# A change to a kernel

A Trainium2 kernel in raw Bass. Each change is traced through the code before it is run; then its result is given, and at the end why.

## The inputs

From the reference program:

~~~python
D_MODEL = 1024
BATCH = 1
SEQ = 512
DEPTH = 1
PLE_DIM = 256
MIX_WIDTH = D_MODEL
ATTN_WIDTH = MIX_WIDTH // 2
CONV_WIDTH = MIX_WIDTH - ATTN_WIDTH
V_DIM = 64
NOPE_DIM = 64
ROPE_DIM = 32
N_ATTN_HEADS = ATTN_WIDTH // V_DIM
Q_RANK = D_MODEL // 4
KV_RANK = D_MODEL // 4
N_CONV_GROUPS = 8
CONV_K = 3
IN_COLS = Q_RANK + KV_RANK + ROPE_DIM + 3 * CONV_WIDTH
D_FF = ((8 * D_MODEL // 3 + 255) // 256) * 256
ROPE_THETA = 10000.0
Q_BLOCK = 128
EPS = 1e-6
DEPTH_2 = 2
CHUNK = 64
N_MIXERS = 2
RET_HEADS = 4
RET_DK = D_MODEL // RET_HEADS
RET_DV = 2 * RET_DK
RET_QK = RET_HEADS * RET_DK
RET_VW = RET_HEADS * RET_DV
ROPE_BASE = 10000.0
ATT_HEADS = 16
ATT_DH = D_MODEL // ATT_HEADS
PAST_CHUNKS = 8
BAND_PAST = PAST_CHUNKS * CHUNK
BAND = (PAST_CHUNKS + 1) * CHUNK
MAX_REL = 256
REL_TABLE = MAX_REL + CHUNK
D_FF_2 = 4 * D_MODEL
_drawn_inputs = setup_inputs
def setup_inputs(seed=0):
    out = dict(first_inputs(seed))
    for name, value in second_inputs(seed + 1).items():
        if name != "x":
            out[name + "_2"] = value
    return out
def setup_inputs(seed=0):
    import zlib
    import numpy as np
    out = dict(_drawn_inputs(seed))
    spreads = {}
    factors = {'ple_norm': 3.065,
     'mix_norm_g_2': 4.024,
     'ret_gn_g_2': 8.0,
     'att_rel_bias_2': 8.0,
     'mlp_norm_g_2': 3.259}
    for name, (base, spread) in spreads.items():
        noise = np.random.default_rng([zlib.crc32(name.encode()), seed]).standard_normal(out[name].shape)
        drawn = base * np.exp(spread * noise) if base else spread * noise
        out[name] = __import__('jax').numpy.asarray(drawn.astype(out[name].dtype))
    for name, factor in factors.items():
        out[name] = (out[name] * factor).astype(out[name].dtype)
    return out
~~~

## The kernel

This version passes the check below. Parts that the changes do not touch are left out, as marked.

~~~python
from contextlib import ExitStack
import concourse.bass as bass
from concourse import mybir
F32 = mybir.dt.float32
F32R = mybir.dt.float32r
I32 = mybir.dt.int32
ALU = mybir.AluOpType
ACT = mybir.ActivationFunctionType
P = 128
S = 512
D = 1024
KD = D // P
CH = 2048
# ... lines 14 to 33 left out
H2 = 16
DH = 64
REL_TABLE = 320
EXT = 640
# ... lines 38 to 51 left out
        self.upto = [sum(groups[:j]) for j in range(len(groups) + 1)]
        self.pair = ((self.groups + 1) // 2, self.groups // 2)
# ... lines 54 to 61 left out
    def chunk(self, j, i=0):
        return Chunk(self, j, i)
    def group(self, pos, i=0):
        return Group(self, pos, i)
class Chunk:
    def __init__(self, ph, j, i):
        self.slot = (ph.chunk0 + j) % 2
# ... lines 69 to 78 left out
class Group:
    def __init__(self, ph, pos, i):
        self.pair = pos % 2
        self.done = ph.group0 + pos + 1 + i * ph.groups
        self.empty = (ph.pair0[self.pair] + pos // 2) * 2 + i * (2 * ph.pair[self.pair])
        self.virgin = isinstance(self.empty, int) and self.empty == 0
    def bank(self, m):
        return 2 * self.pair + m
# ... lines 87 to 89 left out
UKV = Phase(MIX, [4])
UQ = Phase(UKV, [4])
WOUT = Phase(UQ, [1] * 4)
PROJ = Phase(WOUT, [4])
FFN = Phase(PROJ, [1] * 12, 2)
FFN_LAST = Phase(FFN, [1] * 10)
# ... lines 96 to 106 stand in the diff
N_CHUNKS = MLP_B.chunk0 + MLP_B.chunks * MLP_B.iters
class Norm:
    def __init__(self, prev, n, split):
        self.n, self.split = n, split
        self.index = prev.index + 1 if prev else 0
# ... lines 112 to 128 left out
SEMAPHORES = """x_in0 x_in1 p_in rows0_in rows_in pos_in ident_in freq_in kr_in mask_in ext_in ext_out bias_in0
 bias_in1 bias_in2 bias_in3 decay_in ret_tab_in krep_done out_done raw_ready0 raw_ready1 w_hi_ready w_lo_ready group_done
# ... lines 131 to 135 left out
 post_x o_zero ffn_hi ffn_lo ple_x ple_xhi ple_xlo ple_n ple_e
 ret_part ret_tmp ret_qk_hi ret_qk_lo ret_v_hi ret_s ret_sd ret_s_hi ret_s_lo ret_pv ret_o ret_sum
 ret_mean ret_d ret_sq ret_acc ret_var ret_ln ret_rstd ret_ys ret_gate ret_y ret_y_hi ret_y_lo
# ... lines 139 to 145 stand in the diff
        s = {name: ctx.enter_context(nc.semaphore(name)) for name in SEMAPHORES}
        raw_ready = [s["raw_ready0"], s["raw_ready1"]]
        pair_free = [s["pair_free0"], s["pair_free1"]]
# ... lines 149 to 151 left out
        probs_t = nc.alloc_sbuf_tensor_at("probs_t", (P, 8, S), F32R, offset=o_at)
        hn_hi = sb("hn_hi", [P, KD, S], F32R)
        hn_lo = sb("hn_lo", [P, KD, S], F32R)
        hid_at = nc.sbuf_base
        hid_hi = sb("hid_hi", [P, 16, S], F32R)
        hid_lo = sb("hid_lo", [P, 16, S], F32R)
# ... lines 158 to 160 left out
        w_hi = sb("w_hi", [P, 2, CH], F32R)
        w_lo = sb("w_lo", [P, 2, CH], F32R)
        scr = sb("scr", [P, 6, S])
        tab = sb("tab", [P, 2, S])
        aux = sb("aux", [P, 4, S])
# ... lines 166 to 169 left out
        ext = sb("ext", [H2, EXT])
# ... lines 171 to 175 left out
        ps = ctx.enter_context(nc.psum_tensor("ps", [P, 8, S], F32))
# ... lines 177 to 186 left out
        def ukv_parts():
            slot = UKV.chunk0 % 2
# ... lines 189 to 193 left out
        def uq_parts():
            slot = UQ.chunk0 % 2
# ... lines 196 to 218 left out
        class Attention:
            def __init__(self, heads):
                self.heads = heads
            def first(self, h):
                return h == 0
            def rows(self, h):
# ... lines 225 to 245 left out
        EARLY, LATE = (3, 2, 0), (1,)
# ... lines 247 to 254 left out
        class Pair:
            def __init__(self, p):
                self.p, self.group, self.half = p, p // 2, p % 2
                self.slot = 8 * (self.group % 2)
            def rows(self, b):
                return slice(64 * b, 64 * b + 64)
            def qk(self, b):
                q, k, r = self.slot + self.half, self.slot + 2 + self.half, self.rows(b)
                return [(hid_hi[r, q, :], hid_hi[r, k, :]), (hid_hi[r, q, :], hid_lo[r, k, :]),
                        (hid_lo[r, q, :], hid_hi[r, k, :])]
            def v_both(self, b, j):
# ... lines 266 to 274 stand in the diff
                at = b * 1280 + S_OFF[t]
                return sflat[:, at:at + 128 * (t + 1)]
            def score_ps(self, b, t):
                bank, at = {3: ((4, 7), 0), 1: ((4, 7), 0), 2: ((5, 6), 0), 0: ((5, 6), 384)}[t]
                return ps[:, bank[b], at:at + 128 * (t + 1)]
            def trans_ps(self, b, j):
                bank, at = {0: ((4, 7), 0), 1: ((5, 4), 0), 3: ((5, 4), 384), 2: ((6, 6), 256 * b)}[j]
# ... lines 282 to 287 stand in the diff
        def ret_score(j):
            b, at = {0: (4, 0), 1: (5, 0), 3: (5, 384), 2: (6, 0)}[j]
            return ps[:, b, at:at + 512 - 128 * j]
# ... lines 291 to 294 left out
        def _(sp):
            def load(c, src, k):
                if not c.early:
                    sp.wait_ge(s["w_lo_ready"], c.number - 1)
                cols = src.shape[-1]
                dst = raw[:, c.slot, 0:k * cols].rearrange("p (k c) -> p k c", k=k)
                sp.dma_start(dst, src).then_inc(raw_ready[c.slot], 16)
            w_in = T["w_in"][0].rearrange("(k p) c -> p k c", p=P)
            xt = o_buf[:, :, :].rearrange("p (t h) s -> p t (h s)", t=4)
            sp.dma_start(ident[:, :], T["c_ident"]).then_inc(s["ident_in"], 16)
            name, n = GAIN_ROWS[0]
            sp.dma_start(aux[0:n, 1, 0:P], gain_rows(name)).then_inc(s["rows0_in"], 16)
            load(MIX.chunk(0), w_in[:, :, 0:256], KD)
            for half in range(2):
                at = slice(half * 512, half * 512 + 512)
                for t in range(4):
                    sp.dma_start(xt[:, t, at], T["x"][0, t * P:(t + 1) * P, at]).then_inc(s[f"x_in{half}"], 16)
            load(MIX.chunk(1), w_in[:, :, 256:512], KD)
            for name, n in GAIN_ROWS[1:]:
                at = GAIN_AT[name]
                sp.dma_start(aux[at:at + n, 1, 0:P], gain_rows(name)).then_inc(s["rows_in"], 16)
            for half in range(2):
                for n, part in enumerate((1, 2, 0)):
                    at = CONV0 + part * CONV + half * 256
                    load(MIX.chunk(2 + 3 * half + n), w_in[:, :, at:at + 256], KD)
                    if half == 0 and n == 1:
                        sp.wait_ge(s["gains_t"], 2)
                        sp.dma_start(aux[:, 1, :], T["c_causal"]).then_inc(s["mask_in"], 16)
# ... lines 323 to 327 left out
            sp.wait_ge(s["conv_out"], 4)
# ... lines 329 to 333 left out
            sp.dma_start(tab[:, :, :], T["c_ret_rope"]).then_inc(s["ret_tab_in"], 16)
# ... lines 335 to 368 left out
            def load_mlp(ph, layer):
                w1 = T["mlp_w1_2"][layer].rearrange("(k p) (g m c) -> g m p k c", p=P, m=4, c=256)
                w2 = T["mlp_w2_2"][layer].rearrange("(g k p) (m c) -> g m p k c", p=P, k=8, c=256)
                with sp.Fori(0, MLP_GROUPS) as i:
# ... lines 373 to 377 left out
            a_in = T["att_w_in_2"][0].rearrange("(k p) (t g c) -> t g p k c", p=P, t=3, c=256)
            a_out = T["att_w_out_2"][0].rearrange("(g k p) c -> g p k c", p=P, k=2)
            def load_bias(n):
# ... lines 381 to 398 stand in the diff
            for half in range(2):
                sp.wait_ge(s["fin_copied"], 4 * half + 4)
                cols = slice(half * D // 2, half * D // 2 + D // 2)
                sp.dma_start(out[0, :, cols].rearrange("(t p) c -> p t c", p=P), xt[:, :, cols])\
                    .then_inc(s["out_done"], 16)
            sp.wait_ge(s["out_done"], 32)
        @block.gpsimd
        def _(pool):
# ... lines 407 to 417 left out
            pool.dma_start(ext[:, 255:255 + REL_TABLE], T["att_rel_bias_2"][0]).then_inc(s["ext_in"], 16)
            def lo(number, slot):
# ... lines 420 to 434 left out
            first = WOUT.chunk0 + 1
# ... lines 436 to 442 left out
        def _(pe):
            def chunk_ready(c):
                pe.wait_ge(s["w_lo_ready"], c.number + 1)
            def three(o, hi, lo, rhs_hi, rhs_lo, start, stop):
                pe.matmul(o, hi, rhs_hi, start=start, stop=False, skip_group_check=True)
                pe.matmul(o, hi, rhs_lo, start=False, stop=False, skip_group_check=True)
                return pe.matmul(o, lo, rhs_hi, start=False, stop=stop, skip_group_check=True)
            def group_empty(g):
                if not g.virgin:
                    pe.wait_ge(pair_free[g.pair], g.empty)
            def product(c, g, kt, cols, m0, act_hi, act_lo, act_wait=None, ks=None, start=True, stop=True):
                hi = w_hi[:, c.slot, 0:kt * cols].rearrange("p (k c) -> p k c", k=kt)
                lo = w_lo[:, c.slot, 0:kt * cols].rearrange("p (k c) -> p k c", k=kt)
                ks = ks or range(kt)
                if start:
                    group_empty(g)
                for k in ks:
                    if act_wait is not None:
                        act_wait(k)
                    for m in range(2):
                        at = slice((m0 + m) * P, (m0 + m) * P + P)
                        ins = three(ps[:, g.bank(m), :], hi[:, k, at], lo[:, k, at],
                                    act_hi[:, k, :], act_lo[:, k, :], start and k == ks[0], stop and k == ks[-1])
                if stop:
                    ins.then_inc(s["group_done"], 1)
            def normed(norm):
                return lambda k: pe.wait_ge(s["norm_lo"], norm.out0 + k + 1)
            def stat(norm):
                pe.wait_ge(s["norm_acc"], norm.acc0 + norm.n - 1)
                if norm.index:
                    pe.wait_ge(s["norm_ln"], norm.index)
                pe.matmul(ps[:, 7, :], ones[:, :], ssq, start=True, stop=True).then_inc(s["norm_stat"], 1)
# ... lines 475 to 479 left out
            def stat_at(norm, at):
                return lambda k: stat(norm) if k == at else None
# ... lines 482 to 484 left out
            pe.transpose(ps[:, 6, 0:n0], aux[0:n0, 1, 0:P], ident[0:n0, 0:n0]).then_inc(s["gains_t"], 1)
# ... lines 486 to 526 left out
            hi = w_hi[:, c.slot, :].rearrange("p (k t c) -> p k t c", k=2, t=2)
            lo = w_lo[:, c.slot, :].rearrange("p (k t c) -> p k t c", k=2, t=2)
            pe.wait_ge(s["norm_lo"], N_KV.out0 + 2)
            for n in range(2):
# ... lines 531 to 537 left out
                ins.then_inc(s["group_done"], 1)
            for n in range(2):
# ... lines 540 to 546 left out
                ins.then_inc(s["group_done"], 1)
            c = UQ.chunk(0)
            chunk_ready(c)
            hi = w_hi[:, c.slot, :].rearrange("p (k c) -> p k c", k=2)
            lo = w_lo[:, c.slot, :].rearrange("p (k c) -> p k c", k=2)
# ... lines 552 to 608 left out
            for m in range(2):
# ... lines 610 to 615 left out
                product(WOUT.chunk(m), WOUT.group(m), KD, 256, 0, hn_hi, hn_lo, conv_wait, range(4, 8), stop=False)
# ... lines 617 to 657 left out
            def token_major(c, g, halfway=None):
                hi = w_hi[:, c.slot, :].rearrange("p (k c) -> p k c", k=KD)
                lo = w_lo[:, c.slot, :].rearrange("p (k c) -> p k c", k=KD)
# ... lines 661 to 669 left out
                ins.then_inc(s["group_done"], 1)
# ... lines 671 to 679 left out
            def head(h, first=False):
# ... lines 681 to 708 left out
                for n in (4, 5):
                    chunk_ready(RET.chunk(n, h))
                    product(RET.chunk(n, h), RET.group(n, h), KD, 256, 0, hn_hi, hn_lo,
                            sum_hook(h) if n == 4 else None)
                for n in range(4):
# ... lines 714 to 716 left out
                    product(c, RET.group(6 + n, h), 4, 512, 2 * (n % 2), hid_hi[:, 12:16, :],
                            hid_lo[:, 12:16, :],
                            (lambda k: pe.wait_ge(s["ret_y_lo"], h * 4 + k + 1)) if n == 0 else None)
            head(0, first=True)
            with pe.Fori(1, RH) as h:
                head(h)
            def mlp(ph, norm, base):
# ... lines 724 to 733 stand in the diff
                                (lambda k: pe.wait_ge(s["mlp_lo"], base + i * 8 + k + 1)) if m == 0 else None)
                body(0, first=True)
                with pe.Fori(1, MLP_GROUPS) as i:
                    body(i)
            mlp(MLP_A, N_MLPA, 0)
            def pair_scores(p, tiles):
                a = PAIRS[p]
                if tiles is EARLY and a.half == 0:
                    pe.wait_ge(s["att_in_lo"], a.group * 4 + 4)
                for t in tiles:
                    if tiles is LATE:
# ... lines 745 to 747 left out
                    elif p and t == 2:
                        pe.wait_ge(s["two_o"], 2 * p)
# ... lines 750 to 777 left out
            def token_quarter(c, g, t):
                hi = w_hi[:, c.slot, :].rearrange("p (k c) -> p k c", k=KD)
                lo = w_lo[:, c.slot, :].rearrange("p (k c) -> p k c", k=KD)
# ... lines 781 to 783 left out
                at = slice(t * P, t * P + P)
                for k in range(KD):
                    ins = three(o, hn_hi[:, k, at], hn_lo[:, k, at], hi[:, k, :], lo[:, k, :], k == 0, k == KD - 1)
                if t == 3:
                    ins.then_inc(s["group_done"], 1)
            def att_quarter(j, n):
                kind, four = ATT_ORDER[j]
                c, g = ATT.chunk(j), ATT.group(ATT.upto[j])
                if n == 0:
                    chunk_ready(c)
                if kind == "v":
                    token_quarter(c, g, n)
# ... lines 796 to 803 stand in the diff
            product(ATT.chunk(0), ATT.group(0), KD, 256, 0, hn_hi, hn_lo, normed(N_ATT))
            stat_columns(N_ATT)
            stat(N_ATT)
            chunk_ready(ATT.chunk(1))
            product(ATT.chunk(1), ATT.group(1), KD, 256, 0, hn_hi, hn_lo)
            for quarter in range(ATT_QUARTERS):
                p, phase = pair_at(quarter)
                if 0 <= p < ATT_PAIRS:
                    if phase == 0:
                        pair_scores(p, EARLY)
                    if phase == 1:
                        pair_scores(p, LATE)
# ... lines 816 to 831 left out
        def _(act):
            def split(c):
                act.wait_ge(raw_ready[c.slot], c.loads)
                if not c.early:
                    act.wait_ge(s["group_done"], c.two_before)
                act.activation(w_hi[:, c.slot, :], raw[:, c.slot, :], ACT.Copy).then_inc(s["w_hi_ready"], 1)
            def group_ready(g):
                act.wait_ge(s["group_done"], g.done)
            def copy_out(g, m, dst, func=ACT.Copy):
                act.activation(dst, ps[:, g.bank(m), :], func).then_inc(pair_free[g.pair], 1)
            def square(norm, t, src, into=sq):
                if t == 0:
                    if norm.index:
                        act.wait_ge(s["norm_stat"], norm.index)
# ... lines 846 to 851 left out
            def rsqrt_columns(nth, dim):
# ... lines 853 to 856 left out
                act.activation(r_col[:, 0:4], r_col[:, 0:4], ACT.Exp, scale=-0.5).then_inc(s["col_r"], 1)
            def rsqrt(norm, dim, r=r_bc):
                act.wait_ge(s["norm_stat"], norm.index + 1)
                act.activation(r, ps[:, 7, :], ACT.Ln, scale=1.0 / dim, bias=eps[:, 0:1])\
                    .then_inc(s["norm_ln"], 1)
                act.wait_ge(s["norm_ln"], norm.index + 1)
                act.activation(r, r, ACT.Exp, scale=-0.5).then_inc(s["norm_r"], 1)
            def hi_tile(norm, t, dst):
                act.wait_ge(s["norm_tmp"], norm.out0 - N_MIX.split + t + 1)
                act.activation(dst, tmp[:, t % 2, :], ACT.Copy).then_inc(s["norm_hi"], 1)
            def gained_hi(norm, t, at):
                act.activation(hn_hi[:, t, :], x[:, t, :], ACT.Copy, scale=gain(*at)).then_inc(s["norm_hi"], 1)
# ... lines 869 to 880 left out
            act.activation(gains[:, 0:n0], ps[:, 6, 0:n0], ACT.Copy).then_inc(s["gains_ready"], 1)
# ... lines 882 to 884 left out
            for f in range(KD):
                act.wait_ge(s["x_t"], f + 1)
                act.activation(x[:, f, :], ps[:, 4 + f % 4, :], ACT.Copy).then_inc(s["x_copied"], 1)
# ... lines 888 to 896 left out
            act.activation(kr_dst[:, :, 64:128], kr_raw, ACT.Copy).then_inc(s["kr_hi"], 1)
# ... lines 898 to 900 left out
            act.activation(gains[:, n0:], ps[:, 6, n0:N_GAINS], ACT.Copy).then_inc(s["gains_ready"], 1)
# ... lines 902 to 907 left out
            act.activation(tab[:, 1, :], aux[:, 2, :], ACT.Sin).then_inc(s["sin_done"], 1)
            act.activation(tab[:, 0, :], aux[:, 2, :], ACT.Sin, scale=0.5).then_inc(s["sin_done"], 1)
# ... lines 910 to 923 left out
            act.activation(hid_hi[64:96, 4, :], aux[64:96, 0, :], ACT.Copy).then_inc(s["krope_hi"], 1)
# ... lines 925 to 931 left out
            for c, parts in ((UKV.chunk(0), ukv_parts()), (UQ.chunk(0), uq_parts())):
                act.wait_ge(raw_ready[c.slot], c.loads)
                act.wait_ge(s["group_done"], c.two_before)
# ... lines 935 to 955 left out
            for r in range(2):
                act.wait_ge(s["q_rope"], r + 1)
                act.activation(hid_hi[:, 2 + r, :], tmp[:, r, :], ACT.Copy).then_inc(s["qr_hi"], 1)
            for h in range(H1):
                g = UQ.group(2 + h // 4)
                group_ready(g)
                act.activation(hn_hi[0:NOPE, h, :], ps[64 * (h % 2):64 * (h % 2) + 64, g.bank(h % 4 // 2), :],
                               ACT.Copy).then_inc(s["q_nope_hi"], 1)
# ... lines 964 to 971 left out
            def prob_hi(a, h):
                if not a.first(h):
                    act.wait_ge(s["att_pv"], h)
                for j, done in K_ORDER:
                    act.wait_ge(s["att_t"], h * 4 + done)
                    act.activation(a.pt(0, j), a.trans_ps(j), ACT.Copy).then_inc(s["att_hi"], 1)
            def empty_out(a, h):
                act.wait_ge(s["att_pv"], h + 1)
                act.activation(o_buf[a.rows(h), h // 2, :], a.out_ps(h), ACT.Copy).then_inc(s["att_o"], 1)
# ... lines 981 to 1004 left out
            for m, following in enumerate((WOUT.chunk(2), WOUT.chunk(3), PROJ.chunk(0), None)):
# ... lines 1006 to 1013 left out
                if m == 1:
                    for f in range(2):
                        act.wait_ge(s["p_t"], f + 1)
                        act.activation(hid_hi[:, f, :], ps[:, 4 + f, :], ACT.Copy).then_inc(s["p_hi"], 1)
            copy_e(0)
            rsqrt(N_POST, D)
            split(FFN.chunk(0))
            copy_e(1)
            for t in range(KD):
# ... lines 1023 to 1026 left out
                if t in (1, 3):
                    copy_e(2 + t // 2)
                if t == 4:
# ... lines 1030 to 1035 stand in the diff
                    if ph is FFN and j == 0:
                        if not first:
                            act.preload_act_table_set("natural_log_exp_and_others")
                        if first:
# ... lines 1040 to 1047 stand in the diff
                    for m in range(2):
                        act.wait_ge(pair_free[gate.pair], gate.freed(m))
                        act.activation(sq[:, m, :], sq[:, m, :], ACT.Silu).then_inc(s["ffn_silu"], 1)
                    if j or not first:
                        split(ph.chunk(2 * j + 2, i))
                    group_ready(up)
                    split(ph.chunk(2 * j + 3, i))
# ... lines 1055 to 1060 stand in the diff
                    split(FFN.chunk(10 + m, i))
                    if i == 0:
                        for t in (2 * m, 2 * m + 1):
                            square(N_PLE, t, e_buf[:, t, :], aux[:, 0:2, :])
            gate_up(FFN_LAST, 0, 16, 3)
            act.preload_act_table_set("natural_log_exp_and_others")
            for m in range(4):
                g = FFN_LAST.group(6 + m)
                group_ready(g)
# ... lines 1070 to 1076 left out
            for t in range(KD):
                act.wait_ge(s["ple_x"], 2 * t + 2)
                act.activation(hn_hi[:, t, :], x[:, t, :], ACT.Copy).then_inc(s["ple_xhi"], 1)
# ... lines 1080 to 1101 left out
            act.dma_start(aux[:, :, :], T["c_decay"]).then_inc(s["decay_in"], 16)
            act.preload_act_table_set("natural_log_exp_and_others")
            def tokens_hi(g, slot, sem):
                group_ready(g)
                for t in range(4):
                    half = slice((t % 2) * 256, (t % 2) * 256 + 256)
                    act.activation(hid_hi[:, slot + t // 2, half], ps[:, g.bank(t // 2), half], ACT.Copy,
                                   scale=r_col[:, t:t + 1]).then_inc(sem, 1)
            def head(h, first=False):
# ... lines 1111 to 1133 left out
                for d in range(4):
                    act.wait_ge(s["ret_pv"], h * 4 + d + 1)
                    act.activation(o_buf[:, d, :], ps[:, 4 + d, :], ACT.Copy).then_inc(s["ret_o"], 1)
# ... lines 1137 to 1147 left out
                act.activation(rstd[:, :], rstd[:, :], ACT.Exp, scale=-0.5).then_inc(s["ret_rstd"], 1)
                act.preload_act_table_set("silu_and_others")
                for n in range(2):
# ... lines 1151 to 1158 left out
                    for t in (2 * n, 2 * n + 1):
                        act.wait_ge(s["ret_y"], h * 4 + t + 1)
                        act.activation(hid_hi[:, 12 + t, :], o_buf[:, t, :], ACT.Copy).then_inc(s["ret_y_hi"], 1)
# ... lines 1162 to 1164 left out
            head(0, first=True)
            with act.Fori(1, RH) as h:
                head(h)
# ... lines 1168 to 1178 stand in the diff
                            act.wait_ge(pair_free[g.pair], g.freed(t))
                            act.activation(tmp[:, t, :], sq[:, t, :], ACT.Square).then_inc(s["mlp_sq"], 1)
                        for t in range(2):
                            act.wait_ge(s["mlp_sq"], base + i * 8 + 2 * m + t + 1)
                            act.activation(hid_hi[:, 2 * m + t, :], tmp[:, t, :], ACT.Copy)\
# ... lines 1184 to 1187 left out
                up(0, first=True)
# ... lines 1189 to 1209 left out
            def take(j):
                kind, four = ATT_ORDER[j]
                g, slot = ATT.group(ATT.upto[j]), 8 * (four % 2)
                if kind == "v":
                    group_ready(g)
                    for t in range(4):
                        at = slice((t % 2) * 256, (t % 2) * 256 + 256)
                        act.activation(token_parts(four, t)[0], ps[:, g.bank(t // 2), at].rearrange("p (h c) -> p h c", h=4),
                                       ACT.Copy, scale=r_col[:, t:t + 1]).then_inc(s["att_in_hi"], 1)
                elif kind != "o":
                    for m in range(2):
                        act.wait_ge(pair_free[g.pair], g.freed(m))
                        act.activation(hid_hi[:, slot + 2 * "qk".index(kind) + m, :], att_tmp[m], ACT.Copy)\
                            .then_inc(s["att_in_hi"], 1)
# ... lines 1224 to 1231 left out
            def pair_exps(p, b):
                a = PAIRS[p]
                act.wait_ge(s["two_nmx"], 2 * p + b + 1)
                for t in range(4):
                    col = slice(4 * b + t, 4 * b + t + 1)
                    act.activation(a.score_sb(b, t), a.score_sb(b, t), ACT.Exp, bias=nmx[:, col],
                                   accum_out=sm[:, col]).then_inc(s["two_exp"], 1)
            def pair_prob_hi(p, b):
                if p or b:
                    act.wait_ge(s["two_pv"], 2 * p + b)
                for j, done in T_ORDER[b]:
                    act.wait_ge(s["two_t"], 8 * p + 4 * b + done)
# ... lines 1244 to 1282 stand in the diff
            for f in range(KD):
                act.wait_ge(s["fin_t"], f + 1)
                dst = o_buf[:, :, :].rearrange("p (t h) s -> p t (h s)", t=4)[:, :, f * P:(f + 1) * P]
                act.activation(dst, ps[:, f, :].rearrange("p (t c) -> p t c", t=4), ACT.Copy)\
                    .then_inc(s["fin_copied"], 1)
        @block.vector
        def _(dve):
# ... lines 1290 to 1297 left out
            def low(norm, name, src, base, slot):
                hi_ap, lo_ap = base
                dve.wait_ge(s["norm_r"], norm.index + 1)
# ... lines 1301 to 1311 left out
            def gained_lo(norm, t, at):
                dve.wait_ge(s["norm_hi"], norm.out0 + t + 1)
                dve.scalar_tensor_tensor(hn_lo[:, t, :], x[:, t, :], gain(*at), hn_hi[:, t, :].bitcast(F32),
                                         ALU.mult, ALU.subtract).then_inc(s["norm_lo"], 1)
# ... lines 1316 to 1319 left out
            def tokens_lo(g, slot, sem, before):
# ... lines 1321 to 1328 left out
            def scaled(g, m, dst, r=r_bc):
                dve.tensor_tensor(dst, ps[:, g.bank(m), :], r, ALU.mult).then_inc(pair_free[g.pair], 1)
            def group_ready(g):
                dve.wait_ge(s["group_done"], g.done)
            def add_to(g, m, dst):
                dve.tensor_tensor(dst, ps[:, g.bank(m), :], dst, ALU.add).then_inc(pair_free[g.pair], 1)
# ... lines 1335 to 1368 left out
            dve.wait_ge(s["norm_r"], N_MIX.index + 1)
# ... lines 1370 to 1377 left out
            dve.memset(ext[:, 0:255], 0.0).then_inc(s["ext_built"], 1)
            dve.memset(ext[:, 255 + REL_TABLE:], 0.0).then_inc(s["ext_built"], 1)
# ... lines 1380 to 1389 left out
            dve.tensor_tensor(aux[64:96, 0, :], ps[0:32, 4, :], tab[0:32, 0, :], ALU.mult).then_inc(s["krope"], 1)
# ... lines 1391 to 1409 left out
            dve.tensor_tensor(hid_lo[64:96, 4, :], aux[64:96, 0, :], hid_hi[64:96, 4, :].bitcast(F32),
                              ALU.subtract).then_inc(s["krope_lo"], 1)
            for half in range(2):
# ... lines 1413 to 1427 left out
                done = half * 6
                for tap in range(3):
                    for m in range(2):
# ... lines 1431 to 1434 left out
                        else:
                            dve.wait_ge(s["conv"], done + 2 * tap + m - 1)
# ... lines 1437 to 1487 left out
            def masked_scores(a, h):
# ... lines 1489 to 1495 left out
                four = slice(4 * (h % 2), 4 * (h % 2) + 4)
                dve.tensor_scalar(nmx[:, four], mx[:, four], -1.0, None, ALU.mult).then_inc(s["att_nmx"], 1)
            def probabilities(a, h):
                four = slice(4 * (h % 2), 4 * (h % 2) + 4)
# ... lines 1500 to 1552 left out
            def ffn(ph, i, g_hid, kt, next_norm=None):
                for j in range(kt // 2):
                    gate, up = ph.group(2 * j, i), ph.group(2 * j + 1, i)
                    done = g_hid + 2 * j
# ... lines 1557 to 1725 left out
            def mlp(ph, norm, base, next_norm, next_gain):
                dve.wait_ge(s["norm_r"], norm.index + 1)
# ... lines 1728 to 1756 left out
            for h in range(4):
                dve.memset(aux[0:64, h, 448:512], MASKED).then_inc(s["mask_set"], 1)
            mlp(MLP_A, N_MLPA, 0, N_ATT, ("mix_norm_g_2", 8))
            dve.wait_ge(s["norm_r"], N_ATT.index + 1)
            def scale(j):
                kind, four = ATT_ORDER[j]
                if kind in "qk":
                    g = ATT.group(ATT.upto[j])
                    group_ready(g)
                    before = four * 4 + 2 * "qk".index(kind)
                    if before:
                        dve.wait_ge(s["att_in_lo"], before)
                    for m in range(2):
                        dve.scalar_tensor_tensor(att_tmp[m], ps[:, g.bank(m), :],
                                                 DH ** -0.5 if kind == "q" else 1.0, r_bc, ALU.mult, ALU.mult)\
                            .then_inc(pair_free[g.pair], 1)
            def take(j):
                kind, four = ATT_ORDER[j]
                slot = 8 * (four % 2)
                if kind == "v":
                    g = ATT.group(ATT.upto[j])
                    for t in range(4):
                        at = slice((t % 2) * 256, (t % 2) * 256 + 256)
                        hi_part, lo_part = token_parts(four, t)
                        dve.wait_ge(s["att_in_hi"], four * 8 + 4 + t // 2 * 2 + 2)
                        ins = dve.scalar_tensor_tensor(lo_part, ps[:, g.bank(t // 2), at].rearrange("p (h c) -> p h c", h=4),
                                                       r_col[:, t:t + 1], hi_part.bitcast(F32), ALU.mult, ALU.subtract)
                        if t % 2:
                            ins.then_inc(pair_free[g.pair], 1)
                elif kind != "o":
                    at = 2 * "qk".index(kind)
                    for m in range(2):
                        dve.wait_ge(s["att_in_hi"], four * 8 + at + m + 1)
                        dve.tensor_tensor(hid_lo[:, slot + at + m, :], att_tmp[m],
                                          hid_hi[:, slot + at + m, :].bitcast(F32), ALU.subtract)\
                            .then_inc(s["att_in_lo"], 1)
            def add_out(j, parts):
                if ATT_ORDER[j][0] == "o":
                    for n in parts:
                        g = ATT.group(ATT.upto[j] + n)
                        group_ready(g)
                        for m in range(2):
                            add_to(g, m, x[:, 2 * n + m, :])
# ... lines 1800 to 1802 left out
            def pair_masked(p, tiles):
                a = PAIRS[p]
                if tiles is EARLY:
                    for b in range(2):
                        dve.wait_ge(s[f"bias_in{2 * a.half + b}"], a.group * 32 + 32)
                for t in tiles:
                    for b in range(2):
                        dve.wait_ge(s["two_s"], 8 * p + MASK_AT[t, b])
                        col = 4 * b + t
                        dve.tensor_tensor_reduce(a.score_sb(b, t), a.score_ps(b, t), a.bias(b, t), 1.0, FMIN, ALU.add,
                                                 ALU.max, mx[:, col:col + 1]).then_inc(s["two_mx"], 1)
            def pair_negated(p, b):
                dve.wait_ge(s["two_mx"], 8 * p + MASK_AT[1, b])
                four = slice(4 * b, 4 * b + 4)
                dve.tensor_scalar(nmx[:, four], mx[:, four], -1.0, None, ALU.mult).then_inc(s["two_nmx"], 1)
            def pair_probabilities(p, b):
                four = slice(4 * b, 4 * b + 4)
                dve.wait_ge(s["two_exp"], 8 * p + 4 * b + 4)
                dve.reciprocal(rs[:, four], sm[:, four]).then_inc(s["two_rs"], 1)
                dve.wait_ge(s["two_rs"], 2 * p + b + 1)
                for t in range(4):
                    col = 4 * b + t
                    score = PAIRS[p].score_sb(b, t)
                    dve.tensor_scalar(score, score, rs[:, col:col + 1], None, ALU.mult).then_inc(s["two_p"], 1)
            def pair_prob_lo(p, b):
                a = PAIRS[p]
                for j, done in T_ORDER[b]:
                    dve.wait_ge(s["two_hi"], 8 * p + 4 * b + done)
                    dve.tensor_tensor(a.pt(1, j), a.trans_ps(b, j), a.pt(0, j).bitcast(F32), ALU.subtract)\
                        .then_inc(s["two_lo"], 1)
            def pair_sum(p, b):
                here = PAIRS[p].rows(b)
                dve.wait_ge(s["two_shift"], 2 * p + b + 1)
                if b == 0 and p:
                    dve.wait_ge(s["two_ohi"], p)
                dve.tensor_tensor(o_sum[here, :], PAIRS[p].out_ps(b)[here, :], o_shift[here, :], ALU.add)\
                    .then_inc(s["two_o"], 1)
# ... lines 1840 to 1878 stand in the diff
                    for t in (2 * n - 2, 2 * n - 1):
                        gained_lo(N_MLPB, t, ("mlp_norm_g_2", 8 + t))
            for t in (6, 7):
                gained_lo(N_MLPB, t, ("mlp_norm_g_2", 8 + t))
            all_sums(N_MLPB)
            mlp(MLP_B, N_MLPB, MLP_GROUPS * 8, N_FINAL, None)
            dve.wait_ge(s["norm_r"], N_FINAL.index + 1)
# ... lines 1886 to 1896 left out
    half = ROPE // 2
# ... lines 1898 to 1911 left out
def kernel(**inputs):
# ... lines 1913 to 1920 left out
    for name, value in given.items():
        a = _np.ascontiguousarray(value)
        arrays[f"in_{name}"] = a
        tensors[name] = nc.dram_tensor(f"in_{name}", a.shape, _mybir.dt.from_np(a.dtype),
                                       kind="ExternalInput").ap()
# ... lines 1926 to 1929 left out
~~~

## The check

Each version is built for the chip and then run in the instruction-level simulator with its race detector on. The run must end, and the outputs must be finite and agree with the reference within bounds. A version can fail by a data race, a semaphore race, a deadlock, NaN or inf, wrong values, a read of memory that it has not written, or a refusal by the build. The simulator fills memory that was never written with NaN and refuses most reads of bytes that still belong to an earlier tile. The race detector takes semaphore waits and drains, with what follows from them, as order. Queue order serves between TensorE's matmuls and transposes, except in the row-tile case below; on another engine it does not order a compute instruction's write after an earlier compute instruction's read, whatever the distance. It also counts as data races, when nothing orders them, two engines on one PSUM bank and 32-partition quadrant, reads included; two matmuls from different row tiles of one tiling mode into one bank and quadrant; and two Pool instructions in which different Q7 cores both read or both write the same 16 partitions, the cores being counted from each operand's start partition. A wait on an engine's compute instruction covers its earlier compute instructions. Most reads of SBUF or PSUM bytes last written under another tensor's name are refused, padding included.

## Change 1, to the kernel above

~~~diff
--- before.py
+++ after.py
@@ -96,11 +96,12 @@
 GATE = Phase(FFN_LAST, [1] * 4)
 RET = Phase(GATE, [1, 1, 1, 1, 1, 1, 2, 2], RH)
 MLP_A = Phase(RET, [1] * 8, MLP_GROUPS)
-ATT_ORDER = [(kind, g) for kind, g in zip("qkvqkvqkvoqkvooo", (0, 0, 0, 1, 1, 1, 2, 2, 2, 0, 3, 3, 3, 1, 2, 3))]
+ATT_ORDER = [(kind, g) for kind, g in zip("qkvqkvqkvqkvoooo", (0, 0, 0, 1, 1, 1, 2, 2, 2, 3, 3, 3, 0, 1, 2, 3))]
 ATT = Phase(MLP_A, [4 if kind == "o" else 1 for kind, _ in ATT_ORDER])
 ATT_PAIRS = H2 // 2
+BIAS_AFTER = (6, 8, 9, 11, 12, 14)
 ATT_QUARTERS = 4 * (len(ATT_ORDER) - 2)
-ATT_FIRST, ATT_EVERY = 5, 6
+ATT_FIRST, ATT_EVERY = 3, 6
 def pair_at(quarter):
     return divmod(quarter - ATT_FIRST, ATT_EVERY) if quarter >= ATT_FIRST else (-1, -1)
 MLP_B = Phase(ATT, [1] * 8, MLP_GROUPS)
@@ -139,7 +140,7 @@
  two_s two_mx two_nmx two_exp two_rs two_p two_t two_hi two_lo two_pv two_shift two_o two_ohi two_olo
  mlp_sq mlp_hi mlp_lo att_in_hi att_in_lo tab_scaled ffn_silu ffn_part fin_tmp fin_t fin_copied""".split()
 def build(nc, T, out):
-    ext_rows = nc.dram_tensor("ext_rows", (H2, P, EXT), F32, kind="Internal").ap()
+    ext_rows = nc.dram_tensor("ext_rows", (H2, 64, EXT), F32, kind="Internal").ap()
     with ExitStack() as ctx:
         def sb(name, shape, dt=F32):
             return ctx.enter_context(nc.sbuf_tensor(name, shape, dt))
@@ -266,9 +267,14 @@
                 at = (2 * self.half + b) * P
                 return token_values(self.group, j)[:, at:at + P]
             def pt(self, lo, j):
-                return probs_t[:, 4 * lo + j, 0:512 - 128 * j]
-            def out(self, ap):
-                return ap[:, self.slot + 6 + self.half, :]
+                at = 1280 * lo + (0, 512, 896, 1152)[j]
+                return probs_flat[:, at:at + 512 - 128 * j]
+            def out(self, lo):
+                if self.group < 2:
+                    return (hid_hi, hid_lo)[lo][:, self.slot + 6 + self.half, :]
+                if self.p == 4:
+                    return probs_t[:, 5 + lo, :]
+                return (hn_hi, hn_lo)[lo][:, self.p - 5, :]
             def bias(self, b, t):
                 return aux[:, 2 * self.half + b, 512 - 128 * (t + 1):]
             def score_sb(self, b, t):
@@ -282,6 +288,7 @@
                 return ps[:, bank[b], at:at + 512 - 128 * j]
             def out_ps(self, b):
                 return ps[:, 5 + b, :]
+        probs_flat = probs_t[:, :, :].rearrange("p a b -> p (a b)")
         PAIRS = [Pair(p) for p in range(ATT_PAIRS)]
         att_tmp = (rstd[:, :], att_tmp1[:, :])
         o_sum, o_shift = tab[:, 0, :], tab[:, 1, :]
@@ -381,18 +388,18 @@
                 if n >= 4:
                     sp.wait_ge(s["two_mx"], 8 * ((n - 4) // 2) + 8)
                 for q0, width in ((0, 448), (64, 512)):
-                    rows = ext_rows[n].rearrange("q e -> (q e)")[0:P * (EXT - 1)].rearrange("(q e) -> q e", e=EXT - 1)
-                    sp.dma_start(aux[q0:q0 + 64, n % 4, 0:width], rows[q0:q0 + 64, 127:127 + width])\
+                    rows = ext_rows[n].rearrange("q e -> (q e)")[0:64 * (EXT - 1)].rearrange("(q e) -> q e", e=EXT - 1)
+                    sp.dma_start(aux[q0:q0 + 64, n % 4, 0:width], rows[:, 127 - q0:127 - q0 + width])\
                         .then_inc(s[f"bias_in{n % 4}"], 16)
             for j, (kind, g) in enumerate(ATT_ORDER):
                 load(ATT.chunk(j), a_out[g] if kind == "o" else a_in["qkv".index(kind), g], 2 if kind == "o" else KD)
                 if j == 1:
-                    sp.wait_ge(s["ext_out"], 16)
+                    sp.wait_ge(s["ext_out"], H2 * 16)
                     sp.wait_ge(s["mask_set"], 4)
                     for n in range(4):
                         load_bias(n)
-                if j in (6, 8, 9, 11, 12, 14):
-                    pair = 2 + (6, 8, 9, 11, 12, 14).index(j)
+                if j in BIAS_AFTER:
+                    pair = 2 + BIAS_AFTER.index(j)
                     load_bias(2 * pair)
                     load_bias(2 * pair + 1)
             load_mlp(MLP_B, 1)
@@ -724,10 +731,9 @@
                 def body(i, first=False):
                     for m in range(4):
                         chunk_ready(ph.chunk(m, i))
+                        waits = {0: normed(norm), 1: stat_at(norm, 3)}
                         product(ph.chunk(m, i), ph.group(m, i), KD, 256, 0, hn_hi, hn_lo,
-                                normed(norm) if first and m == 0 else None)
-                        if first and m == 0:
-                            stat(norm)
+                                waits.get(m) if first else None)
                     for m in range(4):
                         chunk_ready(ph.chunk(4 + m, i))
                         product(ph.chunk(4 + m, i), ph.group(4 + m, i), 8, 256, 0, hid_hi, hid_lo,
@@ -796,8 +802,15 @@
                 elif kind == "o":
                     if n == 0:
                         pe.wait_ge(s["two_olo"], 2 * four + 2)
-                    out = slice(8 * (four % 2) + 6, 8 * (four % 2) + 8)
-                    product(c, ATT.group(ATT.upto[j] + n), 2, 1024, 2 * n, hid_hi[:, out, :], hid_lo[:, out, :])
+                    g = ATT.group(ATT.upto[j] + n)
+                    hi, lo = (ap[:, c.slot, :].rearrange("p (k c) -> p k c", k=2) for ap in (w_hi, w_lo))
+                    group_empty(g)
+                    for k, a in enumerate(PAIRS[2 * four:2 * four + 2]):
+                        for m in range(2):
+                            at = slice((2 * n + m) * P, (2 * n + m) * P + P)
+                            ins = three(ps[:, g.bank(m), :], hi[:, k, at], lo[:, k, at], a.out(0), a.out(1),
+                                        k == 0, k == 1)
+                    ins.then_inc(s["group_done"], 1)
                 else:
                     product(c, g, KD, 256, 0, hn_hi, hn_lo, None, range(2 * n, 2 * n + 2), n == 0, n == 3)
             chunk_ready(ATT.chunk(0))
@@ -1030,6 +1043,9 @@
                     split(FFN.chunk(1))
             for t in range(2, KD):
                 square(N_FFN, t, x[:, t, :])
+            def spread_ext(n):
+                act.dma_start(ext_rows[n], ext[n:n + 1, :].unsqueeze(1).to_broadcast([1, 64, EXT]))\
+                    .then_inc(s["ext_out"], 16)
             def gate_up(ph, i, g_hid, pairs, first=False):
                 for j in range(pairs):
                     gate, up = ph.group(2 * j, i), ph.group(2 * j + 1, i)
@@ -1040,8 +1056,6 @@
                             split(ph.chunk(2))
                             rsqrt(N_FFN, D)
                             act.wait_ge(s["ext_built"], 3)
-                            act.dma_start(ext_rows, ext[:, :].unsqueeze(1).to_broadcast([H2, P, EXT]))\
-                                .then_inc(s["ext_out"], 16)
                         else:
                             rsqrt(N_PLE, D, rstd[:, :])
                         act.preload_act_table_set("silu_and_others")
@@ -1055,6 +1069,9 @@
                     for m in range(2):
                         act.wait_ge(s["ffn_part"], g_hid + 2 * j + m + 1)
                         act.activation(hid_hi[:, 2 * j + m, :], tmp[:, m, :], ACT.Copy).then_inc(s["ffn_hi"], 1)
+                    if ph is FFN:
+                        for n in range(2):
+                            spread_ext(8 * i + 2 * j + n)
             for i in range(2):
                 gate_up(FFN, i, i * 8, 4, first=i == 0)
                 for m in range(4):
@@ -1168,11 +1185,11 @@
             def mlp(ph, norm, base, next_norm, next_gain):
                 def up(i, first=False):
                     for m in range(4):
-                        if first and m == 0:
-                            rsqrt(norm, D)
                         g = ph.group(m, i)
                         group_ready(g)
                         split(ph.chunk(m + 2, i))
+                        if first and m == 0:
+                            rsqrt(norm, D)
                         if m:
                             act.wait_ge(s["mlp_lo"], base + i * 8 + 2 * m)
                         for t in range(2):
@@ -1244,39 +1261,48 @@
                     act.activation(PAIRS[p].pt(0, j), PAIRS[p].trans_ps(b, j), ACT.Copy).then_inc(s["two_hi"], 1)
             def pair_shift(p, b):
                 act.wait_ge(s["two_pv"], 2 * p + b + 1)
-                if p or b:
-                    act.wait_ge(s["two_o"], 2 * p + b)
+                if p:
+                    act.wait_ge(s["two_o"], 2 * p - 1 + b)
                 here, there = PAIRS[p].rows(b), PAIRS[p].rows(1 - b)
                 act.activation(o_shift[here, :], PAIRS[p].out_ps(b)[there, :], ACT.Copy).then_inc(s["two_shift"], 1)
             def pair_out_hi(p):
-                a = PAIRS[p]
-                if a.group >= 2:
-                    act.wait_ge(s["group_done"], ATT.group(ATT.upto[ATT_ORDER.index(("o", a.group - 2))] + 3).done)
+                if p == 5:
+                    act.wait_ge(s["group_done"], ATT.group(ATT.upto[ATT_ORDER.index(("v", 3))]).done)
                 act.wait_ge(s["two_o"], 2 * p + 2)
-                act.activation(a.out(hid_hi), o_sum, ACT.Copy).then_inc(s["two_ohi"], 1)
-            for quarter in range(ATT_QUARTERS + 1):
+                act.activation(PAIRS[p].out(0), o_sum, ACT.Copy).then_inc(s["two_ohi"], 1)
+            def next_split(quarter):
+                j = 1 + quarter // 4
+                group_ready(ATT.group(ATT.upto[j + 1] - 1))
+                split(ATT.chunk(j + 2) if j < 14 else MLP_B.chunk(0))
+            for quarter in range(ATT_FIRST, ATT_FIRST + ATT_EVERY * ATT_PAIRS):
                 p, phase = pair_at(quarter)
                 j = 1 + quarter // 4
-                if quarter % 4 == 0 and 1 < j < 15:
-                    group_ready(ATT.group(ATT.upto[j + 1] - 1))
-                    split(ATT.chunk(j + 2) if j < 14 else MLP_B.chunk(0))
-                if phase == 1 and 0 < p < ATT_PAIRS:
+                even = p % 2 == 0
+                if phase == 0 and p and p != 6:
                     pair_out_hi(p - 1)
-                if 0 <= p < ATT_PAIRS:
-                    if phase == 1:
-                        pair_exps(p, 0)
-                        pair_exps(p, 1)
-                    if phase == 3:
-                        pair_prob_hi(p, 0)
-                    if phase == 4:
-                        pair_prob_hi(p, 1)
-                    if phase == 5:
-                        pair_shift(p, 0)
-                        pair_shift(p, 1)
-                        if p == ATT_PAIRS - 1:
-                            pair_out_hi(p)
-                if quarter % 4 == 0 and 1 < j < 15:
-                    take(j)
+                if phase == 1:
+                    if even:
+                        group_ready(ATT.group(ATT.upto[j]))
+                        take(j)
+                    pair_exps(p, 0)
+                    pair_exps(p, 1)
+                if phase == 3:
+                    pair_prob_hi(p, 0)
+                    if p == 6:
+                        pair_out_hi(5)
+                    next_split(quarter - 2 if even else quarter)
+                if phase == 4:
+                    pair_prob_hi(p, 1)
+                    if not even:
+                        take(1 + (quarter - 1) // 4)
+                if phase == 5:
+                    pair_shift(p, 0)
+                    pair_shift(p, 1)
+                    if even:
+                        next_split(quarter)
+                        take(j)
+            pair_out_hi(ATT_PAIRS - 1)
+            next_split(52)
             gained_x(N_MLPB, [ATT.group(ATT.groups - n) for n in (4, 3, 2, 1)], "mlp_norm_g_2", 8, MLP_B.chunk(1))
             mlp(MLP_B, N_MLPB, MLP_GROUPS * 8, N_FINAL, None)
             rsqrt(N_FINAL, D)
@@ -1840,39 +1866,50 @@
             def pair_out_lo(p):
                 a = PAIRS[p]
                 dve.wait_ge(s["two_ohi"], p + 1)
-                dve.tensor_tensor(a.out(hid_lo), o_sum, a.out(hid_hi).bitcast(F32), ALU.subtract)\
+                dve.tensor_tensor(a.out(1), o_sum, a.out(0).bitcast(F32), ALU.subtract)\
                     .then_inc(s["two_olo"], 1)
+            def add_quarter(quarter):
+                if quarter >= 0:
+                    add_out(2 + quarter // 4, (quarter % 4,))
             dve.wait_ge(s["mask_set"], 4)
-            for quarter in range(ATT_QUARTERS):
+            for quarter in range(ATT_FIRST, ATT_FIRST + ATT_EVERY * ATT_PAIRS):
                 p, phase = pair_at(quarter)
                 j = 1 + quarter // 4
-                if quarter % 4 == 0 and j > 1:
-                    scale(j)
-                if 0 <= p < ATT_PAIRS:
-                    if phase == 0:
-                        pair_masked(p, EARLY)
-                    if phase == 1:
-                        pair_masked(p, LATE)
-                        pair_negated(p, 0)
-                        pair_negated(p, 1)
-                        if p:
-                            pair_out_lo(p - 1)
-                    if phase == 2:
-                        pair_probabilities(p, 0)
-                        pair_probabilities(p, 1)
-                    if phase == 3:
-                        pair_prob_lo(p, 0)
-                    if phase == 4:
-                        pair_prob_lo(p, 1)
-                    if phase == 5:
-                        pair_sum(p, 0)
-                        pair_sum(p, 1)
-                        if p == ATT_PAIRS - 1:
-                            pair_out_lo(p)
-                if quarter % 4 == 0 and j > 1:
-                    take(j)
-                if quarter and j + (quarter % 4 != 0) < 15:
-                    add_out(1 + (quarter + 3) // 4, ((quarter - 1) % 4,))
+                even = p % 2 == 0
+                if phase != 1 and phase != 4:
+                    add_quarter(quarter - 1)
+                if phase == 0:
+                    pair_masked(p, EARLY)
+                if phase == 1:
+                    pair_masked(p, LATE)
+                    pair_negated(p, 0)
+                    pair_negated(p, 1)
+                    if p and p != 6:
+                        pair_out_lo(p - 1)
+                    take(j if even else j - 1)
+                    add_quarter(quarter - 1)
+                if phase == 2:
+                    pair_probabilities(p, 0)
+                if phase == 3:
+                    if not even:
+                        scale(j)
+                    pair_prob_lo(p, 0)
+                    if p == 6:
+                        pair_out_lo(5)
+                    pair_probabilities(p, 1)
+                if phase == 4:
+                    pair_prob_lo(p, 1)
+                    if not even:
+                        take(1 + (quarter - 1) // 4)
+                    add_quarter(quarter - 1)
+                if phase == 5:
+                    if even:
+                        scale(j)
+                    pair_sum(p, 0)
+                    pair_sum(p, 1)
+            pair_out_lo(ATT_PAIRS - 1)
+            for quarter in range(ATT_FIRST + ATT_EVERY * ATT_PAIRS - 1, ATT_QUARTERS - 4):
+                add_quarter(quarter)
             for n in range(4):
                 add_out(15, (n,))
                 if n:
~~~

### Trace

1. Hunks in order.
- ATT_ORDER becomes q k v for groups 0 to 3, then four o. ATT_FIRST is 3, and BIAS_AFTER names an old tuple.
- `ext_rows` shrinks to (16, 64, 640).
- `pt` is packed into `probs_flat`. `out(lo)` uses hid slots, `probs_t` 5/6 or `hn` 0..2.
- The bias loads read 64 rows, with a wait on `ext_out` of 256.
- PE `mlp` moves `stat` into product m = 1, bank 7.
- PE "o" becomes an explicit loop over two pairs.
- ACT spreads ext in 16 DMAs. `rsqrt` moves after the first `split`.
- `pair_shift` waits on 2p-1+b. The ACT attention loop is rewritten (splits, takes, out_hi).
- The DVE attention loop is rewritten (scale, take, out_lo, probabilities, adds).

2. Order numbers. There are 16 entries: j = 0..11 have one group each and j = 12..15 have four. `upto` is therefore j up to 12, then 16, 20, 24, 28, and ATT_QUARTERS = 56. Pair p covers quarters 3+6p to 8+6p, the last being 50. The product of chunk j >= 2 occupies quarters 4(j-2) to 4(j-2)+3, matching `j = 1 + quarter // 4` on the consumers, which name the chunk that has just finished.

3. ext rows: does the smaller table give the same bias? For q0 = 64 the flat index is q'·639 + 63 + w = 640q' + (63 + w - q'), so ext[127 + w - q] with q = q' + 64, as before. The largest column is 63 + 512 = 575, inside 639. The spreads run for i = 0, 1, j = 0..3, n = 0, 1, which is 16 DMAs of 16 = 256 = `H2 * 16`. The `ext_built` wait precedes them on the first trip. The source is [1, 64, 640] and the destination [64, 640]; the element counts agree, and how the builder treats the extra unit dimension is not printed.

4. Bias loads: after j = 6, n = 4, 5 wait for `two_mx` of 8, reached in pair 0's phase 1. After j = 14, n = 14, 15 wait for 48, reached by pair 5 at quarter 34, while pair 7 needs them at quarter 45. No cycle appears there.

5. Packed probabilities: 512 + 384 + 256 + 128 = 1280 per half, so `pt` ends at 2560, which is exactly slot 5. Pair 4's slots 5 and 6 start there. There is no overlap.

6. MLP: `stat_at(norm, 3)` fires in product m = 1, which fills a bank pair below 4, while `stat` fills bank 7. ACT now waits `norm_stat` after `split(ph.chunk(2))`, which needs only m = 0 done. PE at m = 1 needs chunk 1 and that statistic's inputs, not `rsqrt`. This closes.

7. `pair_shift`: b = 0 overwrites the half of `o_shift` that `pair_sum(p-1, 0)` read, and that increment makes `two_o` 2p-1. b = 1 needs 2p. The values match.

8. ACT takes. Pair 0, phase 1, is quarter 4 with j = 2: `take(2)`, v of group 0. Pair 0, phase 5, is quarter 8 with j = 3: `take(3)`, q of group 1. Pair 1, phase 4, is quarter 13: `take(1 + 12 // 4)` = `take(4)`, k of group 1. Splits run in the order j = 2, 3, 4, giving chunks 4, 5, 6. This repeats every 12 quarters and ends with `next_split(52)`, MLP_B chunk 0. All consistent.

9. DVE takes: do they pair with those? Scale first: even phase 5 gives `scale(3)` at quarter 8, and odd phase 3 (quarter 12) gives `scale(4)`. Take: `take(j if even else j - 1)` in phase 1. Pair 0 is quarter 4, j = 2, so `take(2)`, v0, correct. Pair 1, phase 1, is quarter 3 + 6 + 1 = 10, and j = 1 + 10 // 4 = 3, so the call is `take(2)` again. The chunk whose scaled q lies in `att_tmp` is 3. `take(3)` is never called: phase 4 of pair 1 gives 4, and pair 2's phase 1 (quarter 16, j = 5) gives v1. The middle trip agrees: pair 3 is at quarter 22, j = 6, and takes 5 again instead of 6.

10. What does the second `take(2)` touch? `dve.wait_ge(s["att_in_hi"], four * 8 + 4 + t // 2 * 2 + 2)` asks for 6 and 8, which ACT's `take(2)` already gave at quarter 4. It then reads `ps[:, g.bank(t // 2), at]` for ATT group 2. ATT group 4 (k1, chunk 4) has the same pair parity, hence the same two banks, and PE fills them in quarters 8 to 11 after the first take's `pair_free` increments emptied group 2.

11. Is there an order between them? Before the second take, DVE has waited for pair 1's LATE scores (`two_s`), for `two_mx` and for `two_ohi` of 1. These cover PE only up to its quarter-10 scores and earlier work. The remaining parts of k1, `product(c, g, ..., range(2 * n, 2 * n + 2), n == 0, n == 3)`, for n = 3 at quarter 11 at the least, come later in PE order. Nothing in the second take waits for `group_done` of group 4, and a mid-group part of `product` has no wait on DVE. So TensorE writes banks that VectorE reads, unordered, in all four quadrants. The Trainium skill's page on PSUM states that a TensorE write and a VectorE read of one bank and quadrant raise a collision, and that the hardware does not arbitrate. PE's few lines around the quarter loop are left out, but the group's later matmuls must exist for k1 to finish.

12. Consequences further on. The second take also gives `pair_free` two extra increments, so later `group_empty` waits can pass early. `att_in_lo` stays at 4, because q1 never supplies its two. At quarter 12 `scale(4)` waits for `four * 4 + 2` = 6, which nothing else supplies: DVE stops there. That hang is certain too, but it lies after the colliding reads in DVE's own stream.

13. Remaining places. `out` for p = 6, 7 uses `hn` slots 1, 2, read by all four groups of o3. DVE's tail runs `gained_lo(N_MLPB, t, ...)` for t = 0, 1 after `add_out(15, (1,))`, with groups 2 and 3 possibly unfinished. Whether ACT's `gained_x` holds `norm_hi` back until the last group is in left-out lines, so this stays an open second hazard. `pair_out_hi(5)` itself waits for v3's group before writing `hn`, which closes that end.

14. Weighing. The wrong index `j - 1` at odd phase 1 is certain. It first produces DVE reads of banks that PE is filling with k1, a PSUM bank race, during quarter 10. The hang at `scale(4)` follows at quarter 12. With the race detector on, the race should be reported first; the alternative is that the stalled wait is what gets reported.

Verdict before the run: it fails with a data race (chance of passing: 3 in 100).

### Result

The version failed with a data race.

~~~text
PsumBankConflict: PSUM bank conflict (core 0): DVE READ(ps) and the earlier PE WRITE(ps) both use PSUM bank 0, partitions 0-31, and nothing orders them: the earlier instruction is PE instruction #6975 and engine DVE is only synchronized with PE instructions through #6954.
Prior Instruction I-6337 :  PE Matmult out=[dt.float32@ps_set:[[4096, 128], [1, 512]]] in=[dt.float32r@hn_hi_set+3584:[[4096, 128], [1, 512]], dt.float32r@w_lo_set+3840:[[4096, 128], [1, 128]]] start_tensor_calc=False stop_tensor_calc=True tile_size=(128, 128) tile_position=(0, 0) 
Current Instruction I-12089 : DVE TensorScalarPtr wait:S[att_in_hi]>=6 out=[dt.float32r@hid_hi_set+2112:[[8192, 128], [128, 4], [1, 64]]] in=[dt.float32@ps_set:[[4096, 128], [1, 256]], dt.float32@small_set+32:[[40, 128], [1, 1]], dt.float32@hid_hi_set+2048:[[8192, 128], [128, 4], [1, 64]]] op0=AluOpType.mult reverse0=False op1=AluOpType.subtract reverse1=False apply_transpose=False is_tensor_scalar_addr=False is_scalar_tensor_tensor=True is_tensor_tensor_scan=False negate_second_output=False 
~~~

## Trying a fix

Steps 9 to 11 found it: the DVE read with `att_in_hi` >= 6 is the repeated `take(2)`, on bank 0 against k1's matmul #6975, past #6954. Odd phase 1 needs `take(j)`. Step 13's hazard is mended too: `gained_hi` refills `hn` slots 6, 7 each only after its add from o3's last group.

~~~diff
--- before.py
+++ after.py
@@ -275,5 +275,5 @@
                 if self.p == 4:
                     return probs_t[:, 5 + lo, :]
-                return (hn_hi, hn_lo)[lo][:, self.p - 5, :]
+                return (hn_hi, hn_lo)[lo][:, self.p, :]
             def bias(self, b, t):
                 return aux[:, 2 * self.half + b, 512 - 128 * (t + 1):]
@@ -1887,5 +1887,5 @@
                     if p and p != 6:
                         pair_out_lo(p - 1)
-                    take(j if even else j - 1)
+                    take(j)
                     add_quarter(quarter - 1)
                 if phase == 2:
~~~

Odd phase 1 now takes chunks 3, 6 and 9, then the empty 12, so `att_in_lo` reaches the 6 that `scale(4)` awaits and `pair_free` gets no extra counts. Pairs 5 to 7 use `hn` slots 5 to 7; writing slots 6 and 7 needs `x` from o3's last group, slot 5 is read only by o2. No space is added. The left-out transposes may still wait for both halves' probabilities, a possible deadlock. Chance of passing: 80 in 100.

The patched version passed the check.

The run confirms that `take(j)` removes the conflict and leaves no deadlock over the left-out transposes; the patched version was not run on a chip. It cures the fault and gives up none of the change. The `self.p` line was not tested alone, and its reason rests on left-out lines of `gained_x`. "slot 5 is read only by o2" is false: the q, k and v products read it too, until v3, for which `pair_out_hi(5)` waits.

## Why change 1 failed

The rule, from the check and the Trainium skill's page on PSUM: two engines on one bank and quadrant need an order. Before the change `scale(j)` and `take(j)` ran in the same quarter with the same j, so each chunk was taken once, before its banks were refilled.

A chip would be harmed: where the two accesses meet in time, that page says, the collision raises an error and mostly corrupts the reads. Also `scale(4)` would wait for `att_in_lo` 6, with only 4 ever supplied (not run).

The trace in hindsight. Steps 9 to 11 decided it, and the result confirms them. One number is wrong, in step 3: "The largest column is 63 + 512 = 575"; the last index read is 63 + 511 = 574, so its conclusion stands. Step 14's "during quarter 10" holds for DVE's read; by its k and stop the named matmul is likely of PE's quarter 11, the one that step 11 names. Step 13's second hazard was left open: `gained_lo` for t = 1, and for t = 2 one group later, against slots 1, 2 that o3's later groups read. The patched version lacks it, since `self.p` puts pairs 6 and 7 in slots 6 and 7, written last. Whether it would have fired rests on left-out lines of `gained_x` and was not run. Step 3's unit dimension is settled, as the patched version builds and passes with it.

To carry over. When a software pipeline is re-phased over units of different length, tabulate for each phase and parity which chunk every engine scales, takes and splits, and check that each chunk is taken exactly once; a repeated take passes its wait on old counts and can read a bank already being refilled.
